# A change to a kernel

A Trainium2 kernel in raw Bass. Each change is traced through the code before it is run; then its result is given, and at the end why.

## The inputs

From the reference program:

~~~python
D_MODEL = 1024
BATCH = 1
SEQ = 256
DEPTH = 2
CTX_LEN = 256
GRID_W = 64
Q_BLOCK = 128
ROPE_THETA = 10000.0
EPS = 1e-6
F_GROUPS = 4
F_GROUP_DIM = 128
F_WIDTH = F_GROUPS * F_GROUP_DIM
MLA_HEADS = 8
MLA_Q_RANK = 256
MLA_KV_RANK = 256
MLA_NOPE_DIM = 64
MLA_ROPE_DIM = 32
MLA_QK_DIM = MLA_NOPE_DIM + MLA_ROPE_DIM
MLA_V_DIM = 64
MLA_WIDTH = MLA_HEADS * MLA_V_DIM
GQA_HEADS = 8
GQA_KV_HEADS = 2
GQA_GROUP = GQA_HEADS // GQA_KV_HEADS
GQA_HEAD_DIM = 64
GQA_WIDTH = GQA_HEADS * GQA_HEAD_DIM
GQA_KV_WIDTH = GQA_KV_HEADS * GQA_HEAD_DIM
N_BRANCHES = 3
D_FF = 4 * D_MODEL
N_MOD = 6
KV_COLS = MLA_KV_RANK + MLA_ROPE_DIM + 2 * GQA_KV_WIDTH
KV_SPLITS = (MLA_KV_RANK, MLA_KV_RANK + MLA_ROPE_DIM, MLA_KV_RANK + MLA_ROPE_DIM + GQA_KV_WIDTH)
REST_SPLITS = (F_WIDTH, F_WIDTH + MLA_Q_RANK, F_WIDTH + MLA_Q_RANK + GQA_WIDTH)
IN_COLS = KV_COLS + F_WIDTH + MLA_Q_RANK + GQA_WIDTH + N_BRANCHES * D_MODEL
D_FF_2 = 2816
NSA_HEADS = 8
NSA_GROUPS = 2
NSA_DH = 64
def setup_inputs(seed=0):
    out = dict(first_inputs(seed))
    for name, value in second_inputs(seed + 1).items():
        if name != "x":
            out[name + "_2"] = value
    return out
def setup_inputs(seed=0):
    import zlib
    import numpy as np
    out = dict(_drawn_inputs(seed))
    spreads = {}
    factors = {'ctx': 6.179,
     'b_ada': 4.541,
     'b_gate': 8.0,
     'mla_q_g': 8.0,
     'mla_kv_g': 8.0,
     'w_uq': 5.197,
     'w_uk': 5.846,
     'gqa_q_g': 8.0,
     'gqa_k_g': 8.0,
     'cmp_pos_k_2': 4.296,
     'gla_a_b_2': 2.969}
    for name, (base, spread) in spreads.items():
        noise = np.random.default_rng([zlib.crc32(name.encode()), seed]).standard_normal(out[name].shape)
        drawn = base * np.exp(spread * noise) if base else spread * noise
        out[name] = __import__('jax').numpy.asarray(drawn.astype(out[name].dtype))
    for name, factor in factors.items():
        out[name] = (out[name] * factor).astype(out[name].dtype)
    return out
~~~

## The kernel

This version passes the check below. Parts that the changes do not touch are left out, as marked.

~~~python
from contextlib import ExitStack, contextmanager
import concourse.bass as bass
from concourse import mybir
F32 = mybir.dt.float32
F32R = mybir.dt.float32r
ALU = mybir.AluOpType
ACT = mybir.ActivationFunctionType
AX = mybir.AxisListType.X
P = 128
D = 1024
KD = D // P
CTX, SEQ = 256, 256
TOK = CTX + SEQ
LAYERS = 2
# ... lines 15 to 17 left out
MODS = 6 * D // P
# ... lines 19 to 29 left out
GH, DV, CHUNK = 4, 256, 64
# ... lines 31 to 33 left out
SLOTS = 4
SLOT = 2048
# ... lines 36 to 42 stand in the diff
    [("b_ada", 96), ("ln1_g", 16), ("ln1_b", 16)],
    [("c_ctx", 8), ("c", 8), ("b_gate", 48), ("ln2_g", 16), ("ln2_b", 16), ("mla_q_g", 4), ("mla_kv_g", 4), ("gqa_q_g", 2),
# ... lines 45 to 48 left out
VEC = {}
# ... lines 50 to 53 left out
        VEC[_name] = (_t, _r, _n)
# ... lines 55 to 67 left out
def shape_constants():
# ... lines 69 to 94 left out
    rows = np.repeat(np.arange(SEQ // grid_w), grid_w).astype(np.float32)
# ... lines 96 to 112 left out
    stat = np.zeros((P, 8))
# ... lines 114 to 127 left out
    def one_hot(dist):
        hot = np.zeros((BUCKETS + 1,) + dist.shape, np.float32)
        b = np.where(dist >= 0, bucket(dist), BUCKETS)
        for k in range(BUCKETS + 1):
            hot[k] = b == k
# ... lines 133 to 141 stand in the diff
        self.regs = []
        self.bank, self.rotating = 0, BANKS
    def value(self, name, off=0, div=1):
        v = (self.count.get(name, 0) + off) // div
        for reg, per in self.regs:
            n = per.get(name, 0)
            assert n % div == 0, (name, n)
            if n:
                v = reg * (n // div) + v
        return v
    def next(self, name, n=1):
        self.count[name] = self.count.get(name, 0) + n
        return self.value(name)
    def take(self):
        b = self.bank
        self.bank = (b + 1) % self.rotating
        return b, self.next(f"bank{b}")
    def rotate(self, n):
        self.bank, self.rotating = 0, n
    def ahead(self):
        return self.bank, self.value(f"bank{self.bank}", 1)
    def again(self, b):
        return b, self.next(f"bank{b}")
# ... lines 165 to 192 left out
        before = dict(self.count)
# ... lines 194 to 201 left out
class Chip:
    def __init__(self, nc, ctx):
# ... lines 204 to 233 left out
        self.bias = hbuf[:, at:at + 2 * P * HEADS].rearrange("p (h u) -> p h u", h=HEADS)
# ... lines 235 to 238 left out
        self.vecT = sb("vecT", len(VEC_TILES) * P)
        self.mods = sb("mods", LAYERS * 2 * MODS)[:, :].rearrange("p (m s) -> p m s", s=2)
        self.silu_c = sb("silu_c", 2 * KD + 30)
# ... lines 242 to 247 left out
        self.mod_rows = [hid_v[:, :], p_cmp[:, :]]
        self.stat = sb("stat", 64)
        self.rstd = sb("rstd", 40)
        self.ps = ctx.enter_context(nc.psum_tensor("ps", [P, BANKS, 512], F32))
        self.panel_landed = [sem(f"panel_landed{s}") for s in range(SLOTS)]
        self.half_ready = [sem(f"half_ready{s}") for s in range(SLOTS)]
        self.hi_ready = [sem(f"hi_ready{s}") for s in range(SLOTS)]
        self.lo_ready = [sem(f"lo_ready{s}") for s in range(SLOTS)]
        self.panel_begun = sem("panel_begun")
        self.bank_done = [sem(f"bank_done{b}") for b in range(BANKS)]
# ... lines 258 to 264 stand in the diff
            "mods_summed", "even_ready", "squared_qk", "normed", "latent_rounded", "rstd_ready", "roped", "row_max", "prob_ready",
# ... lines 266 to 271 left out
    def area(self, at, *dims, rounded=False):
        n = 1
        for d in dims:
            n *= d
        v = (self.arena_r if rounded else self.arena)[:, at:at + n]
        if len(dims) == 1:
            return v
        names = "abcd"[:len(dims)]
        return v.rearrange(f"p ({' '.join(names)}) -> p {' '.join(names)}", **dict(zip(names[1:], dims[1:])))
    def split(self, hi, lo, *dims):
        return self.area(hi, *dims, rounded=True), self.area(lo, *dims, rounded=True)
    def moved(self, result):
        return self.bank_read[result[0]], result[1]
# ... lines 285 to 288 left out
        t, r, _ = VEC[name]
# ... lines 290 to 300 left out
        self.rows = base[:, TOK + 288:TOK + 288 + 9 * nt].rearrange("p (t c) -> p t c", t=nt)
        self.high = rounded[:, TOK + 468:TOK + 468 + 3 * nt].rearrange("p (t c) -> p t c", t=nt)
        self.scales = base[:, TOK + 324:TOK + 324 + 2 * nt].rearrange("p (t c) -> p t c", t=nt)
# ... lines 304 to 307 left out
CKV_HI, CKV_LO, CQ_HI, CQ_LO, VG, KG, QG, DFT1, KR, QR, QN, KN, FIN, OM, VM = (
# ... lines 309 to 322 left out
GATE1, OA_HI, OB_HI, MIXED2, MIXED2_HI = QA, GA, STATE + 1024, VB, RB
# ... lines 324 to 329 stand in the diff
SH1, SC1, G1, SH2, SC2, G2 = (KD * j for j in range(6))
HALVES = [(0, CTX), (CTX, TOK)]
N_VEC = len(VEC)
# ... lines 333 to 337 left out
def units(l):
# ... lines 339 to 345 stand in the diff
AHEAD = (6, 7, 8, 9, 13, 14, 15, 16), (2, 3, 4, 5, 6, 7, 7, 8)
def dft_steps(l):
    todo = [(half, g) for half in ((0, 1) if l == 0 else (1,)) for g in range(4)]
    return {1 + j: u for j, u in enumerate(todo)}
# ... lines 350 to 353 left out
def build(nc, W, out, scratch, copies):
    with ExitStack() as ctx:
        k = Chip(nc, ctx)
        S, ps, area = k.sem, k.ps, k.area
# ... lines 358 to 412 left out
        def modulated(sc, sh, halves):
            return lambda kt: [(slice(*HALVES[s]), k.mods[:, sc + kt, s:s + 1], k.mods[:, sh + kt, s:s + 1])
                               for s in halves]
# ... lines 416 to 423 stand in the diff
        token_ends, ones_r = area(ENDS, TOK, rounded=True), area(ENDS + TOK, P, rounded=True)
# ... lines 425 to 435 left out
        def _(sp):
            T = Tally()
            def slot():
                s, _, n = T.whole_panel() if T.kind(1) == "a" else T.panel()
                if not (isinstance(n, int) and n <= SLOTS):
                    sp.wait_ge(k.panel_begun, n - SLOTS + 1)
                return s
            def load(s, parts):
                for j, (dst, src) in enumerate(parts):
                    last = j == len(parts) - 1
                    sp.dma_start(dst, src).then_inc(
# ... lines 447 to 449 left out
            def rows(w, r0=0, n=None):
                v = w.rearrange("o (k p) n -> p (o k) n", p=P)
                return v if n is None else v[:, r0:r0 + n, :]
            def ada(l, c0):
                s, _, n = T.whole_panel()
                if not (isinstance(n, int) and n <= SLOTS):
                    sp.wait_ge(k.panel_begun, n - SLOTS + 1)
# ... lines 457 to 467 left out
            def early_group(group, landed):
                for v, j in zip(early_panels(group), first[2 * group:2 * group + 2]):
                    sp.dma_start(v, rows(W["w_ada"][0:1])[:, :, j * 256:j * 256 + 256]).then_inc(S[landed], 16)
# ... lines 471 to 493 left out
            for name, (t, r, n) in VEC.items():
# ... lines 495 to 499 left out
                if name in ("gqa_q_g", "gqa_k_g"):
                    for half in range(2):
                        sp.dma_start(vn[r:r + n, t, half * HD:(half + 1) * HD], src).then_inc(S["vec_in"], 16)
                    n_vec += 2
                else:
                    sp.dma_start(vn[r:r + n, t, :], flat.rearrange("(r p) -> r p", p=P)).then_inc(S["vec_in"], 16)
# ... lines 506 to 508 left out
            def modulations(first, n):
                for j in range(first, first + n):
                    ada(j // (MODS // 2), j % (MODS // 2) * 256)
            def project(l):
# ... lines 513 to 520 left out
                if l == 0:
                    sp.dma_start(k.const[:, EARLY:], W["consts"][:, EARLY:NCONST]).then_inc(S["late_const_in"], 16)
                    sp.wait_ge(k.bank_read[BIAS_AT[0]], BIAS_AT[1])
                    sp.dma_start(scratch, k.bias_row).then_inc(S["row_out"], 16)
                    sp.wait_ge(S["row_out"], 16)
# ... lines 526 to 531 left out
                if l == 0:
                    sp.dma_start(copies, scratch.unsqueeze(0).broadcast_to([P, HEADS, 512])).then_inc(S["row_copied"], 16)
# ... lines 534 to 540 left out
                load(s, [(at(s, 1536, 2, 256), rows(W["w_uk"][l:l + 1])[:, :, 0:256])] + [(uqn[:, t], uq[:, t, :, 0:NOPE]) for t in range(2)]
# ... lines 542 to 545 left out
            def feature_rows(name, l):
                rows_of = [W[f"{name}_g"][l:l + 1, :], W[f"{name}_b"][l:l + 1, :], W["minus_ones"]]
# ... lines 548 to 553 stand in the diff
                go = W["w_go"][lay].rearrange("o (a c d) n -> a d (o c) n", a=2, d=HD)
                def gates(g, n):
                    for j in range(2):
                        s = slot()
                        c0 = GATE0 + g * D + n + j * 256
                        load(s, [(at(s, 0, KD, 256), w_in[:, :, c0:c0 + 256])])
                def out_of(name, n):
                    s = slot()
# ... lines 562 to 577 stand in the diff
                    if j == 0:
# ... lines 579 to 585 stand in the diff
                    for j in range(4):
                        s = slot()
                        load(s, [(at(s, 0, KD, 256), rows(W["w1"][lay])[:, :, bass.ds(i * 1024 + j * 256, 256)])])
                if l == 0:
                    with sp.Fori(0, 4) as i, T.loop(i, 4, {"panel": 4}):
# ... lines 591 to 593 left out
                else:
                    sp.wait_ge(S["row_copied"], 16)
# ... lines 596 to 690 left out
        def _(pe):
# ... lines 692 to 762 left out
            def flip(o, src):
                return pe.transpose(o, src, ident)
# ... lines 765 to 848 left out
            def coefficients(cols, sums, scratch, tiles, group=False):
# ... lines 850 to 870 left out
                parts = [bank() for _ in range(3)]
# ... lines 872 to 923 left out
            def rescale(b, at):
                pe.wait_ge(*k.moved((b, T.value(f"bank{b}"))))
# ... lines 926 to 931 stand in the diff
                if before:
                    mods_turned(before, ada["group"] - 1)
                ada["group"] += 1
            def modulated_last():
                mods_turned(ada["rows"], ada["group"] - 1)
                ada["rows"] = None
            def project(l, cols, behind=None):
# ... lines 939 to 945 left out
                else:
# ... lines 947 to 969 left out
                    scales = T.last()
# ... lines 971 to 1042 left out
            def attention(l, cols):
                todo = units(l)
                n = cols.stop - cols.start
                first = None
# ... lines 1047 to 1049 left out
                def scores(kind, half, pair, q):
                    keys = slice(0, HALVES[half][1])
                    qs = slice(HALVES[half][0] + q * P, HALVES[half][0] + q * P + P)
                    bs = []
                    for j in range(4):
                        b, v = T.again(SCORE + j)
                        pe.wait_ge(k.bank_read[b], v - 1)
                        bs.append(b)
                        c, a, at = head_of(pair, j)
                        x, y = (qn[at, c, qs], kn[at, c, keys]) if kind == "m" else (qg[at, c, qs], kg[at, keys])
                        mm = products(ps[:, b, 0:keys.stop], [(x, y)], stop=kind == "g")
                        if kind == "g":
                            mm.then_inc(k.bank_done[b], 1)
                    for j in range(4 if kind == "m" else 0):
                        r0 = HD * (j % 2) + ROPE * (j // 2)
                        rot = slice(r0, r0 + ROPE)
                        products(ps[:, bs[j], 0:keys.stop], [(qr[rot, pair, qs], kr[rot, keys])], start=False) \
                            .then_inc(k.bank_done[bs[j]], 1)
# ... lines 1068 to 1092 left out
                    mm.then_inc(k.bank_done[b], 1)
                dense(2)
# ... lines 1095 to 1104 stand in the diff
                        modulate()
                    if u == LAST[l]:
                        modulated_last()
                    if first:
                        pe.wait_ge(*k.moved(first))
# ... lines 1110 to 1114 left out
                        first = None
                    if u in dft_steps(l):
# ... lines 1117 to 1120 left out
                        for t in range(2):
                            c0 = HALVES[half][0] + t * P
# ... lines 1123 to 1125 left out
                        first = T.last()
# ... lines 1127 to 1137 left out
            def branches(l, cols):
                n = cols.stop - cols.start
                for c in range(2):
                    for g in range(1, 3):
# ... lines 1142 to 1144 left out
                        w = view(panel(), 0, 4, 512)
                        if c == 0:
# ... lines 1147 to 1152 stand in the diff
                done = []
                for j in range(3):
# ... lines 1155 to 1175 left out
            def mlp(l, cols, behind):
# ... lines 1177 to 1201 left out
                bs, part, scale = behind
                two_panels(n, cols, bs, part)
# ... lines 1204 to 1209 stand in the diff
                    for m in tiles:
# ... lines 1211 to 1656 left out
        def _(pool):
# ... lines 1658 to 1663 left out
            def low(halved=False, parts=4):
                s, _, _ = T.panel()
                if halved:
                    pool.wait_ge(k.half_ready[s], T.next(f"half{s}"))
                else:
                    pool.wait_ge(k.hi_ready[s], T.split_rounds(s))
                for c0 in range(0, SLOT, SLOT // parts):
                    if halved and c0 == SLOT // 2:
                        pool.wait_ge(k.hi_ready[s], T.split_rounds(s))
# ... lines 1673 to 1686 stand in the diff
                    low()
            for l in range(LAYERS):
                for j in range(PANELS_2):
                    if j in WHOLE:
                        T.whole_panel()
                    elif j == NARROW:
# ... lines 1693 to 1696 left out
        def _(act):
# ... lines 1698 to 1727 left out
            def modulation(group, row):
                b, v = row or T.take()
                act.wait_ge(k.bank_done[b], v)
                act.activation(k.mod_rows[group % 2], ps[:, b, :], ACT.Copy).then_inc(k.bank_read[b], 1)
# ... lines 1732 to 1921 left out
            def attention(l, cols):
# ... lines 1923 to 1944 left out
                for u in range(len(todo) + 1):
# ... lines 1946 to 1959 left out
                    if second is not None:
# ... lines 1961 to 1963 left out
                        c0 = HALVES[half][0]
# ... lines 1965 to 1971 left out
                    if u in OPENED[l]:
                        for m in (gates, gates + 1):
                            b, v = T.take()
                            act.wait_ge(k.bank_done[b], v)
                            act.activation(mixed[:, m, cols], ps[:, b, 0:n_cols], ACT.Sigmoid,
                                           bias=k.vec("b_gate", l * 3 * KD + m)).then_inc(k.bank_read[b], 1)
# ... lines 1978 to 1991 left out
            def branches(l, cols, attended):
# ... lines 1993 to 1997 left out
                for c in range(2):
                    for g in range(1, 3):
                        for j in range(3):
# ... lines 2001 to 2003 left out
                            for m in (2 * j, 2 * j + 1):
# ... lines 2005 to 2008 left out
                                act.activation(gate(m)[:, cols], ps[:, b, 0:n], ACT.Sigmoid,
                                               bias=k.vec("b_gate", (l * 3 + g) * KD + 4 * c + m)).then_inc(k.bank_read[b], 1)
# ... lines 2011 to 2016 stand in the diff
                    act.wait_ge(k.bank_done[summed[3][0]], summed[3][1])
# ... lines 2018 to 2039 left out
            def mlp(l, cols, behind):
# ... lines 2041 to 2046 left out
                def both_rectified(j):
# ... lines 2048 to 2051 left out
                    for m, (b, _) in enumerate(tiles):
                        used = (b + BANKS - HID_SLOTS) % BANKS
                        act.wait_ge(k.bank_read[used], T.value(f"bank{used}", -1 if used in [t for t, _ in tiles] else 0))
                        act.wait_ge(S["up_summed"], T.next("up_summed"))
                        act.activation(relu(l, j + m), ps[:, b, 0:SEQ], ACT.Relu).then_inc(S["relu_ready"], 1)
                def up(panels=range(4)):
                    for j in panels:
# ... lines 2059 to 2062 left out
                        for m in range(2):
                            used = (T.bank + BANKS - HID_SLOTS) % BANKS
                            act.wait_ge(k.bank_read[used], T.value(f"bank{used}"))
# ... lines 2066 to 2070 left out
                for j in range(4, 8):
# ... lines 2072 to 2075 left out
                    if l == 0:
                        rectified(j, *T.take())
# ... lines 2078 to 2083 stand in the diff
                    up()
                up(range(3))
                split()
                for kt in range(2):
                    used = (T.bank + BANKS - 2 + kt) % BANKS
                    act.wait_ge(k.bank_read[used], T.value(f"bank{used}"))
# ... lines 2090 to 2094 left out
                for kt in range(2, 4 * KD):
                    if kt >= HID_SLOTS:
                        act.wait_ge(S["hid_used"], T.next("hid_used"))
                    else:
                        used = (T.bank + BANKS - HID_SLOTS + kt) % BANKS
                        act.wait_ge(k.bank_read[used], T.value(f"bank{used}"))
# ... lines 2101 to 2366 left out
            def squared_rows(t):
                for n in range(2):
# ... lines 2369 to 2372 left out
                    if n == 0:
                        act.activation(row_means[:, t:t + 1], row_sums[:, 2 * t:2 * t + 1], ACT.Identity, scale=1.0 / D,
                                       bias=eps).then_inc(S["row_means"], 1)
                act.wait_ge(S["row_means"], T.next("row_means"))
                act.activation(row_stds[:, t:t + 1], row_sums[:, 2 * t + 1:2 * t + 2], ACT.Sqrt, scale=1.0 / D,
                               bias=row_means[:, t:t + 1]).then_inc(S["row_stds"], 1)
# ... lines 2379 to 2388 left out
        def _(dve):
# ... lines 2390 to 2397 left out
            dve.memset(k.silu_c[:, :], 0.0).then_inc(S["silu_zero"], 1)
            def modulation(group, b, v, plus_one=False):
# ... lines 2400 to 2402 left out
                bias = k.vecT[:, t * P + r + four.start:t * P + r + four.stop]
                bias, rows = over(bias.unsqueeze(2), [P, 4, 2]), k.stat[:, 48:56].rearrange("p (m s) -> p m s", s=2)
                strips = ps[:, b, :].rearrange("p (m g r) -> p m r g", m=4, g=4)[:, :, 0:2, :]
                dve.tensor_reduce(rows, strips, AX, ALU.add).then_inc(S["mods_summed"], 1)
                dve.wait_ge(S["mods_summed"], T.next("mods_summed"))
                if plus_one:
                    dve.scalar_tensor_tensor(k.mods[:, four, :], rows, 1.0, bias, ALU.add, ALU.add).then_inc(k.bank_read[b], 1)
                    dve.wait_ge(*k.moved((b, v)))
                    return
                dve.tensor_tensor(k.mods[:, four, :], rows, bias, ALU.add).then_inc(k.bank_read[b], 1)
                dve.wait_ge(*k.moved((b, v)))
            def scales(rows, step="dve_step"):
                for sc in rows:
                    ins = dve.tensor_scalar(k.mods[:, sc:sc + KD, :], k.mods[:, sc:sc + KD, :], 1.0, None, ALU.add)
                ins.then_inc(S[step], 1)
                dve.wait_ge(S[step], T.next(step))
            ada = {"group": 0, "turn": False, "done": []}
            def modulate(rows=True):
                if rows:
                    skip(1)
                if ada["turn"]:
                    g = ada["group"] - 1
                    ada["done"].append((FIRST_GROUPS[g] if g < len(FIRST_GROUPS) else g, *T.take()))
                ada["turn"] = rows
                ada["group"] += rows
            def modulations(plus_one=()):
                for group, b, v in ada["done"]:
                    modulation(group, b, v, group in plus_one)
                ada["done"] = []
            def first_norm():
                rows, minus, total, std = area(XN, 4, D), k.stat[:, 0:4], k.stat[:, 12:16], k.stat[:, 8:12]
                for t in range(4):
                    if t % 2 == 0:
                        sem = ("ctx_in", "x_in")[t // 2]
                        dve.wait_ge(S[sem], T.next(sem, 16))
                    dve.tensor_reduce(total[:, t:t + 1], rows[:, t, :], AX, ALU.add).then_inc(S["dve_step"], 1)
                    dve.wait_ge(S["dve_step"], T.next("dve_step"))
                    dve.tensor_scalar(minus[:, t:t + 1], total[:, t:t + 1], -1.0 / D, None, ALU.mult) \
                        .then_inc(S["minus_mean"], 1)
                skip(1)
                def moved(kts):
                    for kt in kts:
                        b, v = T.take()
                        dve.wait_ge(k.bank_done[b], v)
                        dve.tensor_copy(k.xT[:, kt, :], ps[:, b, :]).then_inc(k.bank_read[b], 1)
                moved(range(4))
                dve.wait_ge(S["token_std"], T.next("token_std"))
# ... lines 2450 to 2513 left out
                dve.tensor_copy(scratch.high, coef).then_inc(S["dve_step"], 1)
# ... lines 2515 to 2520 left out
                dve.tensor_copy(high, scales).then_inc(S["dve_step"], 1)
# ... lines 2522 to 2545 left out
                dve.tensor_scalar(means, means, 1.0 / D, None, ALU.mult).then_inc(S["dve_step"], 1)
# ... lines 2547 to 2552 left out
                dve.tensor_scalar(mean_of[4], mean_of[4], -1.0, EPS, ALU.mult, ALU.add).then_inc(S["dve_step"], 1)
# ... lines 2554 to 2592 left out
                    dve.scalar_tensor_tensor(gb, gm, mean_of[0], gb, ALU.mult, ALU.add).then_inc(S["dve_step"], 1)
                    dve.wait_ge(S["dve_step"], T.next("dve_step"))
                    dve.tensor_tensor(q, q, coef[:, :, 7], ALU.add).then_inc(S["dve_step"], 1)
                    dve.wait_ge(S["dve_step"], T.next("dve_step"))
                    dve.wait_ge(S["std_ready"], T.next("std_ready"))
                    dve.scalar_tensor_tensor(tmp[6], std, mean_of[4], gb, ALU.mult, ALU.add).then_inc(S["dve_step"], 1)
                    dve.tensor_tensor(q, q, tmp[5], ALU.subtract).then_inc(S["dve_step"], 1)
                    dve.reciprocal(var, std).then_inc(S["dve_step"], 1)
                    dve.wait_ge(S["dve_step"], T.next("dve_step", 3))
                    dve.tensor_tensor(tmp[6], tmp[6], std, ALU.mult).then_inc(S["dve_step"], 1)
                    dve.scalar_tensor_tensor(coef[:, :, 2], std, mean_of[5], gm, ALU.mult, ALU.add).then_inc(S["dve_step"], 1)
# ... lines 2604 to 2611 left out
                    dve.tensor_tensor(outer, minus_m, minus_m, ALU.mult).then_inc(S["dve_step"], 1)
# ... lines 2613 to 2707 left out
            def attention(l, cols):
# ... lines 2709 to 2713 left out
                def moved(kind, half, pair, q):
                    b, n = out_of
                    dve.wait_ge(k.bank_done[b], n)
                    o = om if kind == "m" else og
                    c0 = HALVES[half][0] + q * P
                    dve.tensor_copy(o[:, 2 * pair:2 * pair + 2, c0:c0 + P], ps[:, b, 0:2 * P].rearrange("p (c q) -> p c q", c=2)) \
                        .then_inc(k.bank_read[b], 1)
# ... lines 2721 to 2754 left out
                for u in range(len(todo) + 1):
# ... lines 2756 to 2774 left out
                    if u in dft_steps(l):
                        b, v = T.take()
                        dve.wait_ge(k.bank_done[b], v)
                        first = ps[:, b, :].rearrange("p (t c) -> p t c", t=2)
# ... lines 2779 to 2800 left out
                    if u > 0:
# ... lines 2802 to 2808 stand in the diff
                    x = k.xT[:, :, cols]
                    dve.tensor_scalar(x, x, ALPHA, None, ALU.mult)
                for part, x_split in zip(branch[1:], branch_split[1:]):
                    dve.wait_ge(S["branch_rounded"], T.next("branch_rounded"))
# ... lines 2813 to 2818 stand in the diff
                        if (c, g) == (1, 2):
                            mixed_low(0, cols)
                            mixed_low(1, cols)
                        for t in range(4):
# ... lines 2823 to 2825 left out
                            dve.wait_ge(*k.moved(((b + 4) % BANKS, T.value(f"bank{(b + 4) % BANKS}"))))
# ... lines 2827 to 2831 left out
                            dve.tensor_tensor(m, m, ps[:, b, 0:n], ALU.add).then_inc(k.bank_read[b], 1)
# ... lines 2833 to 2839 stand in the diff
                dve.tensor_tensor(mixed_split[1][:, two, cols], mixed[:, two, cols], mixed_split[0][:, two, cols],
                                  ALU.subtract).then_inc(S["mixed_split"], 1)
            def residual(tile, b, cols, halves, g):
                for s in halves:
                    c0, c1 = HALVES[s]
                    x = k.xT[:, tile, c0:c1]
                    ins = dve.scalar_tensor_tensor(x, ps[:, b, c0 - cols.start:c1 - cols.start],
# ... lines 2847 to 2849 left out
            for l in range(LAYERS):
# ... lines 2851 to 2888 left out
                bs, parts, scale = coefficients(cols, scratch, 4, group=True)
# ... lines 2890 to 2907 left out
                for j in range(4, 8):
                    if l == 0:
                        squared(j, hid[:, j, :])
                    elif j % 2 == 0:
# ... lines 2912 to 2917 stand in the diff
                        if l == 0:
                            squared(j, outs[j])
                        elif j % 2 == 0:
                            both_squared(j, outs[j:j + 2])
                def low(kt):
                    dve.wait_ge(S["hid_rounded"], T.next("hid_rounded"))
                    dve.tensor_tensor(hid_lo[:, kt, :], hid[:, kt, :], hid_hi[:, kt % HID_SLOTS, :], ALU.subtract) \
                        .then_inc(S["hid_split"], 1)
# ... lines 2926 to 2943 left out
                for m in range(KD):
# ... lines 2945 to 2949 left out
                    if l == 1:
                        b, v = tiles[m]
                        dve.wait_ge(k.bank_done[b], v)
                        dve.scalar_tensor_tensor(y[:, m, :], ps[:, b, LOW], k.mods[:, mod + G2 + m, 1:2], y[:, m, :], ALU.mult,
                                                 ALU.add).then_inc(S["lows_added"], 1)
# ... lines 2955 to 2958 left out
                    if l == 1:
                        dve.wait_ge(S["lows_added"], T.next("lows_added"))
                        dve.scalar_tensor_tensor(y[:, m, :], ps[:, b, MAIN], k.mods[:, mod + G2 + m, 1:2], y[:, m, :], ALU.mult,
                                                 ALU.add).then_inc(k.bank_read[b], 1)
# ... lines 2963 to 2965 left out
                _, parts, scale = behind
# ... lines 2967 to 3009 left out
                dve.tensor_scalar(hi, x, 1.0, None, ALU.mult).then_inc(S["dve_step"], 1)
# ... lines 3011 to 3049 left out
                    dve.tensor_tensor(ps[:, b, 0:SEQ], ps[:, b, 0:SEQ], rstd2, ALU.mult).then_inc(S["dve_step"], 1)
# ... lines 3051 to 3090 left out
                dve.scalar_tensor_tensor(z, z, 0.0, t1, ALU.min, ALU.subtract).then_inc(S["dve_step"], 1)
# ... lines 3092 to 3136 left out
                dve.tensor_reduce(st, pc, AX, ALU.max).then_inc(S["dve_step"], 1)
# ... lines 3138 to 3142 left out
                    dve.tensor_reduce(st, pc, AX, ALU.add).then_inc(S["dve_step"], 1)
# ... lines 3144 to 3146 left out
                    dve.tensor_tensor(st, st, heads3[:, :, :, 0], ALU.mult).then_inc(S["dve_step"], 1)
# ... lines 3148 to 3153 left out
                def moved(u):
                    b, n = out_of[u // 2]
                    dve.wait_ge(k.bank_done[b], n)
                    return dve.tensor_copy(oa[:, u // 2, :], ps[:, b, 0:SEQ]).then_inc(k.bank_read[b], 1)
                def scores(u):
                    c, q = u // 2, u % 2
                    n = (q + 1) * P
                    for a in range(2):
                        b, v = T.take()
                        dve.wait_ge(k.bank_done[b], v)
                        dve.tensor_tensor(prob2[q][:, a], ps[:, b, 0:2 * n].rearrange("p (j t) -> p j t", j=2),
                                          over(k.bias[:, c + 4 * a, 2 * P - n:2 * P].unsqueeze(1), [P, 2, n]),
                                          ALU.add) \
                            .then_inc(k.bank_read[b], 1)
                    dve.wait_ge(*k.moved(T.last()))
                    dve.tensor_reduce(k.stat[:, 16 * q:16 * q + 4].rearrange("p (a j) -> p a j", a=2), prob2[q], AX, ALU.max,
                                      negate=True).then_inc(S["nsa_max"], 1)
# ... lines 3171 to 3177 left out
                    dve.tensor_tensor(two, two, heads3[:, q, c:c + 5:4, 1:3], ALU.mult).then_inc(S["dve_step"], 1)
# ... lines 3179 to 3272 left out
                        dve.tensor_tensor(ps[:, b, 0:SEQ], gate1[:, m, :], ps[:, b, 0:SEQ], ALU.mult).then_inc(S["dve_step"], 1)
# ... lines 3274 to 3326 left out
def kernel(**inputs):
# ... lines 3328 to 3333 left out
    feed, W = {}, {}
    for name, a in arrays.items():
        feed[f"in_{name}"] = a
        W[name] = nc.dram_tensor(f"in_{name}", a.shape, mybir.dt.from_np(a.dtype), kind="ExternalInput").ap()
    out = nc.dram_tensor("out", (1, SEQ, D), F32, kind="ExternalOutput").ap()
    scratch = nc.dram_tensor("bias_by_distance", (HEADS, 512), F32, kind="Internal").ap()
# ... lines 3340 to 3343 left out
~~~

## The check

Each version is built for the chip and then run in the instruction-level simulator with its race detector on. The run must end, and the outputs must be finite and agree with the reference within bounds. A version can fail by a data race, a semaphore race, a deadlock, NaN or inf, wrong values, a read of memory that it has not written, or a refusal by the build. The simulator fills memory that was never written with NaN and refuses most reads of bytes that still belong to an earlier tile.

## Change 1, to the kernel above

~~~diff
--- before.py
+++ after.py
@@ -36,7 +36,7 @@
 ADA_FIRST = 8
 EARLY_ADA = 4
 ADA = LAYERS * MODS // 2
-PANELS_1, PANELS_2 = 168, 107
+PANELS_1, PANELS_2 = 156, 107
 LAND = 192
 BANKS = 8
 VEC_TILES = [
@@ -133,9 +133,10 @@
         return hot
     toeplitz = one_hot(255 - np.arange(512))
     return {"consts": consts, "minus_ones": -np.ones((1, D), np.float32), "bucket_of_distance": toeplitz}
-RING = "a" * (ADA_FIRST - EARLY_ADA) + "d" * 10 + "a" * 14 + "dddd" + "a" * 12 + "d" * 50 \
-    + "d" * 10 + "a" * 8 + "dddd" + "a" * 2 + "d" * 50
-assert len(RING) == PANELS_1 and RING.count("a") == ADA - EARLY_ADA - 2 * LAYERS
+RING = "a" * (ADA_FIRST - EARLY_ADA) + "d" * 10 + "a" * 14 + "dddd" + "a" * 10 + "d" * 50 + "d" * 10 + "dddd" + "d" * 50
+BY_VECTOR, LAST_GROUP = range(17, 23), ADA // 2 - 1
+assert len(RING) == PANELS_1 and RING.count("a") == ADA - EARLY_ADA - 2 * LAYERS - 2 * len(BY_VECTOR)
+SHORT = (*range(28, 32), *range(42, 46), *range(102, 110))
 class Tally:
     def __init__(self):
         self.count = {}
@@ -258,7 +259,7 @@
         self.bank_read = [sem(f"bank_read{b}") for b in range(BANKS)]
         self.sem = {name: sem(name) for name in (
             "act_step", "dve_step",
-            "const_in", "late_const_in", "third_in", "fourth_in", "group_in", "half_shifted", "c_in", "first_vec_in", "vec_in", "ctx_in", "x_in", "minus_mean", "token_squared", "token_std",
+            "const_in", "late_const_in", "third_in", "fourth_in", "group_in", "attention_done", "first_half_in", "second_half_in", "half_summed", "half_shifted", "c_in", "first_vec_in", "vec_in", "ctx_in", "x_in", "minus_mean", "token_squared", "token_std",
             "token_normed", "table_in", "neg_row", "silu_zero", "row_out",
             "row_copied", "bias_in", "gain_rows_in", "rows_summed", "rows_squared", "row_means", "row_stds", "row_rstds", "rows_gained", "first_rows", "last_rows", "out_done",
             "y_ready", "feature_rows_in", "features_rounded", "feature_split", "gains_ready", "shifted", "strips_half", "var_ready", "std_ready", "rows_ready", "squared", "scaled", "h_plain", "h_rounded", "h_ready",
@@ -324,6 +325,7 @@
 ENDS, SCRATCH_Y, NORM_SCRATCH = QN, 12288, 1024
 XN, VN, TABLE, HOT, BIAS_ROW = 0, 4096, 9216, 9344, VM
 SUM_ROWS = 10
+ADA_IN = VG
 SEEN = (2 * P - P - CMP_BLOCK) // CMP_STRIDE + 1
 BIAS_AT = 6, 4
 FIRST_GROUPS = (0, 2, 1, 3)
@@ -339,7 +341,7 @@
     return [(kind, half, pair, q) for kind in "mg" for half in ((0, 1) if l == 0 else (1,)) for pair in range(HEADS // 4)
             for q in range(2)]
 SCORE, FEW = 4, 4
-GROUPS, LAST = ((0, 1, 2, 3, 4, 5, 6, 11, 11, 12, 12, 13, 14), (0, 1, 2, 3, 7)), (15, 8)
+GROUPS, LAST = ((0, 1, 2, 3, 4, 5, 6, 11, 11, 12, 13, 14), ()), (15, None)
 OPENED = (7, 8, 9, 10), (3, 4, 5, 6)
 FOURIER = (15, 16), (7, 8)
 ROUND = 10, 6
@@ -416,8 +418,14 @@
         def early_panels(group):
             two = [v[:, :] for v in k.early[1:3]] if group == 2 else [area(XN + j * SLOT, SLOT) for j in range(2)]
             return [v.rearrange("p (k n) -> p k n", k=KD) for v in two]
+        def gate_bank(T, j):
+            return (T.bank + 2 + j) % BANKS
         def chain_panels():
             return [area(OM + j * SLOT, KD, 256) for j in range(2)]
+        def landed_half(x):
+            return area(ADA_IN + x * SLOT, KD // 2, 4 * P)
+        def products_summed(n):
+            return (area(ADA_IN + 2 * SLOT, 4 * P), area(ADA_IN + 2 * SLOT + 4 * P, 4 * P), *k.mod_rows)[n % 4]
         def norm_scratch(cols, last):
             at_last = area(SCRATCH_Y, NORM_SCRATCH), area(SCRATCH_Y, NORM_SCRATCH, rounded=True)
             return NormScratch(at_last if last else k.beside_h, (cols.stop - cols.start) // P)
@@ -548,6 +556,16 @@
                 for j in range(3):
                     sp.dma_start(k.feature_rows[3 * j:3 * j + 3, :], rows_of[j].broadcast_to([3, D])) \
                         .then_inc(S["feature_rows_in"], 16)
+            def by_halves():
+                n = T.next("by_vector") - 1
+                c0 = (BY_VECTOR[n] - MODS // 4) * 4 * P
+                for x in range(2):
+                    if n == 0 and x == 0:
+                        sp.wait_ge(S["attention_done"], 1)
+                    elif n > 0:
+                        sp.wait_ge(S["half_summed"], KD * (n - 1) + KD // 2 * (x + 1))
+                    sp.dma_start(landed_half(x), rows(W["w_ada"][1:2])[:, KD // 2 * x:KD // 2 * (x + 1), c0:c0 + 4 * P]) \
+                        .then_inc(S[("first_half_in", "second_half_in")[x]], 16)
             def mix_and_mlp(l):
                 lay = slice(l, l + 1)
                 w_in = rows(W["w_in"][lay])
@@ -562,16 +580,21 @@
                     v = at(s, 0, 4, 512)
                     load(s, [(v[HD * a:HD * a + HD], go[a][:, :, n:n + 512]) for a in range(2)]
                          if name == "w_go" else [(v, rows(W[name][lay])[:, :, n:n + 512])])
-                modulations(*((8, 14) if l == 0 else (36, 8)))
+                if l == 0:
+                    modulations(8, 14)
                 for n in (0, 512):
                     gates(0, n)
-                modulations(*((22, 12) if l == 0 else (44, 2)))
+                if l == 0:
+                    modulations(22, 10)
                 for n in (0, 512):
                     out_of("w_fo", n)
                 for n in (0, 512):
                     for g, name in ((1, "w_mo"), (2, "w_go")):
                         gates(g, n)
                         out_of(name, n)
+                        if l == 0 and (g, n) != (2, 512):
+                            for _ in range(2):
+                                by_halves()
                 for j in range(4):
                     s = slot()
                     load(s, [(at(s, 0, KD, 256), rows(W["w_o"][lay])[:, :, 256 * j:256 * j + 256])])
@@ -579,7 +602,7 @@
                         first_out = T.count["panel"]
                 sp.wait_ge(k.panel_begun, first_out)
                 for j, v in enumerate(chain_panels()):
-                    c0 = ((34 if l == 0 else 46) + j) * 256
+                    c0 = ((32 if l == 0 else 46) + j) * 256
                     sp.dma_start(v, rows(W["w_ada"][1:2])[:, :, c0 - MODS * P:c0 - MODS * P + 256]).then_inc(S["group_in"], 16)
                 feature_rows("ln1", l)
                 with sp.Fori(0, 4) as i, T.loop(i, 4, {"panel": 4}):
@@ -926,6 +949,13 @@
                 T.again(b)
                 products(ps[:, b, 0:at.stop - at.start], [(ones_r[32:34, :], token_ends[32:34, at])]) \
                     .then_inc(k.bank_done[b], 1)
+            def sums_turned_of(n, b):
+                T.again(b)
+                pe.wait_ge(k.bank_read[b], T.value(f"bank{b}") - 1)
+                pe.wait_ge(S["half_summed"], T.next("half_summed", KD))
+                for t in range(4):
+                    mm = flip(ps[:, b, t * P:t * P + P], products_summed(n)[:, t * P:t * P + P])
+                mm.then_inc(k.bank_done[b], 1)
             ada = {"rows": None, "group": 0}
             def modulate(landed=None):
                 before, ada["rows"] = ada["rows"], modulation(landed)
@@ -1095,10 +1125,10 @@
                 pe.wait_ge(S["roped"], T.next("roped"))
                 T.rotate(FEW)
                 for u in range(len(todo) + 1):
+                    if u < len(todo):
+                        scores(*todo[u])
                     if u > 0:
                         turned = probabilities_turned(todo[u - 1][1])
-                    if u < len(todo):
-                        scores(*todo[u])
                     if u == 0:
                         fin_in = dense(1)
                     for _ in range(GROUPS[l].count(u)):
@@ -1147,6 +1177,9 @@
                             pe.wait_ge(S["branch_split"], T.next("branch_split"))
                         for m in (0, 2):
                             two_results(n, [tile(w, m + j, branch_split[g], cols) for j in range(2)])
+                        if l == 0 and (c, g) != (1, 2):
+                            for j in range(2):
+                                sums_turned_of(2 * (2 * c + g - 1) + j, gate_bank(T, j))
             def mix_out(cols):
                 n = cols.stop - cols.start
                 scratch = norm_scratch(cols, False)
@@ -1204,6 +1237,7 @@
                 rescale(scale, slice(0, n))
                 up(2)
                 modulated_last()
+                ada["group"] = LAST_GROUP
                 with pe.Fori(0, 3) as i, T.loop(i, 3, {"panel": 4, "tiles": 8}):
                     up(4)
                 def down_halves(tiles, bs, w, kt):
@@ -1673,14 +1707,13 @@
                     part = slice(c0, c0 + SLOT // parts)
                     ins = pool.tensor_tensor(k.ring_lo[s][:, part], k.ring[s][:, part], k.ring_hi[s][:, part], ALU.subtract)
                 ins.then_inc(k.lo_ready[s], 1)
-            unrolled = RING.rindex("a") + 3
-            while unrolled < RING.rindex("a") + 5 or (PANELS_1 - unrolled) % SLOTS:
-                unrolled += 1
+            unrolled = SHORT[-1] + 3
+            assert (PANELS_1 - unrolled) % SLOTS == 0
             for j, kind in enumerate(RING[:unrolled]):
                 if kind == "a":
                     T.whole_panel()
                 else:
-                    low(parts=8 if j > 2 * SLOTS and "a" in RING[j - 4:j] else 4)
+                    low(parts=8 if j in SHORT else 4)
             rest = PANELS_1 - T.count["panel"]
             with pool.Fori(0, rest // SLOTS) as i, T.loop(i, rest // SLOTS, {"panel": SLOTS}):
                 for _ in range(SLOTS):
@@ -2011,6 +2044,9 @@
                         if (c, g) == (1, 2):
                             mixed_half(0, cols, summed)
                         summed = [T.take() for _ in range(4)]
+                        if l == 0 and (c, g) != (1, 2):
+                            for j in range(2):
+                                T.again(gate_bank(T, j))
                 return summed
             def mixed_half(c, cols, summed):
                 for j in range(2 * c, 2 * c + 2):
@@ -2078,6 +2114,7 @@
                     elif j % 2 == 1:
                         both_rectified(j - 1)
                 modulated_last()
+                ada["group"] = LAST_GROUP
                 def rounded(kt):
                     act.activation(hid_hi[:, kt % HID_SLOTS, :], hid[:, kt, :], ACT.Copy).then_inc(S["hid_rounded"], 1)
                 with act.Fori(0, 2) as i, T.loop(i, 2, {"panel": 4, "tiles": 8, **({"up_summed": 8} if l else {})}):
@@ -2802,7 +2839,7 @@
                         out_of = T.take()
                 moved(*todo[-1])
                 T.rotate(BANKS)
-                scales((l * MODS + SC2,) + ((MODS + SC1,) if l == 0 else ()))
+                scales((l * MODS + SC2,) + ((MODS + SC1,) if l == 0 else ()), "attention_done")
             def branches(l, cols):
                 n = cols.stop - cols.start
                 if l == 0:
@@ -2813,6 +2850,9 @@
                     dve.tensor_tensor(x_split[1][:, :, cols], part[:, :, cols], x_split[0][:, :, cols], ALU.subtract) \
                         .then_inc(S["branch_split"], 1)
                 added = {}
+                if l == 0:
+                    for n_th in range(2):
+                        products_added(n_th)
                 for c in range(2):
                     for g in range(1, 3):
                         skip(4)
@@ -2833,7 +2873,38 @@
                             added[4 * c + t] = b, v
                             if (c, g, t) == (1, 2, 2):
                                 mixed_low(2, cols)
+                        if l == 0 and (c, g) != (1, 2):
+                            n_th = 2 * (2 * c + g - 1)
+                            for j in range(2):
+                                summed_columns(n_th + j, gate_bank(T, j))
+                            for j in range(2 if (c, g) != (1, 1) else 0):
+                                products_added(n_th + 2 + j)
                 mixed_low(3, cols)
+            def products_added(n):
+                total = products_summed(n)
+                for kt in range(KD):
+                    x = kt // (KD // 2)
+                    if kt % (KD // 2) == 0:
+                        landed = ("first_half_in", "second_half_in")[x]
+                        dve.wait_ge(S[landed], T.next(landed, 16))
+                    w, scale = landed_half(x)[:, kt % (KD // 2), :], k.silu_c[:, 2 * kt + 1:2 * kt + 2]
+                    if kt == 0:
+                        dve.tensor_scalar(total, w, scale, None, ALU.mult).then_inc(S["half_summed"], 1)
+                    else:
+                        dve.wait_ge(S["half_summed"], T.value("half_summed"))
+                        dve.scalar_tensor_tensor(total, w, scale, total, ALU.mult, ALU.add).then_inc(S["half_summed"], 1)
+                    T.next("half_summed")
+            def summed_columns(n, b):
+                t, r, _ = VEC["b_ada"]
+                first = 4 * BY_VECTOR[n]
+                bias = k.vecT[:, t * P + r + first:t * P + r + first + 4]
+                columns = k.stat[:, 48:52]
+                b, v = T.again(b)
+                dve.wait_ge(k.bank_done[b], v)
+                dve.tensor_reduce(columns, ps[:, b, :].rearrange("p (m r) -> p m r", m=4), AX, ALU.add).then_inc(S["mods_summed"], 1)
+                dve.wait_ge(S["mods_summed"], T.next("mods_summed"))
+                dve.tensor_tensor(k.mods[:, first:first + 4, 1], columns, bias, ALU.add).then_inc(k.bank_read[b], 1)
+                dve.wait_ge(*k.moved((b, v)))
             def mixed_low(j, cols):
                 two = slice(2 * j, 2 * j + 2)
                 dve.wait_ge(S["mixed_rounded"], T.next("mixed_rounded"))
@@ -2912,6 +2983,7 @@
                         both_squared(j, [hid[:, j + m, :] for m in range(2)])
                 modulate(rows=False)
                 modulations()
+                ada["group"] = LAST_GROUP
                 with dve.Fori(0, 2) as i, T.loop(i, 2, {"tiles": 8, "relu_ready": 8, **({"up_low_moved": 8} if l else {})}):
                     outs = [hid[:, bass.ds(i * 8 + (8 + j), 1), :].rearrange("p o n -> p (o n)") for j in range(8)]
                     for j in range(8):
~~~

### Trace

1. The hunks, in order.
 - `PANELS_1` goes from 168 to 156.
 - `RING` is shortened. `BY_VECTOR` = 17..22, `LAST_GROUP` and `SHORT` are new.
 - New semaphores: `attention_done`, `first_half_in`, `second_half_in`, `half_summed`.
 - `ADA_IN = VG` reuses arena columns.
 - `GROUPS`/`LAST` lose one layer-0 entry and all layer-1 entries.
 - New helpers: `gate_bank`, `landed_half`, `products_summed` (two arena buffers plus the two `mod_rows`).
 - SP gains `by_halves`, with changed `modulations` and chain offsets.
 - PE gains `sums_turned_of`, moves `scores` before `probabilities_turned`, and sets the group to `LAST_GROUP`.
 - Pool's unroll count and `parts` change.
 - ACT gains two `T.again` calls and the group assignment.
 - DVE gains `products_added` and `summed_columns`, and `scales` steps on `attention_done`.

2. Do the panel counts agree? The ring is 4+10+14+4+10+50+10+4+50 = 156. Its "a" count is 28, and `ADA - EARLY_ADA - 2*LAYERS - 2*6` = 48-4-4-12 = 28. The `dddd` after 14 "a" is 28..31, the first d's after 10 "a" are 42..45, and the last `dddd` is 102..105, so `SHORT` stays in range. `unrolled` = 109+3 = 112, and 156-112 = 44 = 11*4. Both assertions hold.

3. Does every modulation group appear once? Layer 0 streams panels 8..21 and 22..31, which are groups 4..15. That is 12 groups against 12 entries in `GROUPS[0]`. The chain panels 32, 33 are group 16. `BY_VECTOR` covers 17..22, and layer 1's chain 46, 47 is group 23. PE's count reaches 16 and the chain raises it to 17. `modulated_last` uses 16, and then the counter is set to 23 on PE, ACT and DVE alike. `LAST[1]` = None never equals u, and there is no pending row there. Closed.

4. `by_halves` addresses: n=0 gives c0 = (17-12)*512 = 2560, and n=5 gives 5120..5632 of 6144. It is called for (1,0), (2,0), (1,512), twice each, so six times. `landed_half` is [128, 4, 512] = 2048 columns, matching its source. Each DMA semaphore gets 16 per half. The next DMA on it is issued only after `half_summed` reaches 8(n-1)+4(x+1), when DVE has already waited on the earlier landing. First trip: x=0 waits `attention_done` >= 1, and x=1 follows it in SP's order. Middle, n=3: 20, then 24. Last, n=5: 36, then 40. These are the fourth and eighth multiply of panel n-1. Overwriting a landed half is ordered.

5. Can SP, DVE and PE block each other? DVE sets `attention_done` before `products_added(0)`, and SP needs only that for n=0. `by_halves(1)` needs DVE's panel 0 only. `by_halves(2)` stands behind the `w_go` load, whose slot needs `w_mo` begun by PE. PE needs `branch_split`, which DVE issues before `products_added(0)`. DVE's `products_added(2)` comes after `summed_columns(0)` and `(1)`, which need PE's turn after `w_mo`. For panel 4, SP needs `half_summed` 28 and 32, both from panel 3, and its `w_mo` slot needs `w_go` begun. PE reaches that after bank reads that DVE has already made. No cycle in the printed waits.

6. Buffer rotation: panel 4 rewrites buffer 0 after `summed_columns(0)` waited on `bank_done`, so PE's four flips of buffer 0 are over. Panels 2 and 3 write `mod_rows`. Their last attention use is group 15, whose bank DVE must have read before the `MODS + SC1` scaling (columns 56..63, groups 14 and 15). Closed for the attention groups.

7. Banks: each (c, g) takes four gate and four result banks, so `T.bank` returns to its start b. `gate_bank` names b+2 and b+3, gate banks that ACT has read. PE's `again` raises the count and waits `bank_read` >= count-1. DVE's `again` waits `bank_done` at the same count and then increments `bank_read`. ACT's two `again` calls keep its tally equal. On the last trip (1,2) none of the three engines does it. PSUM collisions are excluded by these waits.

8. Arithmetic: DVE's `scale` is `silu_c[:, 2*kt+1]`, a [P,1] fp32 operand. `total` accumulates eight terms, each waiting on `T.value("half_summed")`, so the read-after-write that the Trainium skill's VectorE page warns about is guarded. The transpose and reduction over r then sum partitions, and the bias columns start at 4*17 = 68. The operands are one PSUM input or SBUF only, so they are legal. Freedom of VG's columns rests on left-out addresses.

9. Moving `scores` before `probabilities_turned`: score banks 4..7 are held with `T.again` and wait `bank_read` of unit u-1. The turned banks rotate over 0..3, so the tallies keep their order. Does ACT's write of unit u's probabilities rely on scores(u) following turned(u-1) on PE? ACT's lines and the probability buffer are left out, so this is open.

10. What do the new writers cover in `mods`? The layout is `"p (m s) -> p m s", s=2`. The old `modulation` writes `k.mods[:, four, :]`, both s. The new one writes `k.mods[:, first:first + 4, 1]`, only s=1. For columns 68..91, s=0 no longer has a printed writer: layer 1 has no streamed groups, and the two chain groups cover 64..67 and 92..95.

11. Is s=0 of those columns read? Layer-1 consumers of the MLP gate use `1:2`. However, `scales((l * MODS + SC2,) + ...)` still runs for l=1. SC2 = 32, so sc = 80, and the instruction is `dve.tensor_scalar(k.mods[:, sc:sc + KD, :], k.mods[:, sc:sc + KD, :], 1.0, None, ALU.add)`. It reads columns 80..87 with both s. Groups 20 and 21 (n=3 and 4) wrote s=1 only.

12. Could something else have filled them? `mods` is its own `sb("mods", ...)` tensor, so no arena traffic lands there. The printed memset covers `silu_c` only, and the diff adds none. Eight lines at the start of the DVE block are left out. Before the change every column was written in full, so a clear there would have had no use. On the printed lines, s=0 holds the NaN fill, and NaN + 1.0 writes NaN back to `mods`.

13. Does it reach the output? The printed layer-1 MLP reads s=1, so the result itself may be finite. The NaN still appears in an executed instruction on the way, on every schedule.

14. Weighing: the counts, waits, banks and arithmetic of the new path close. The reordered scores stay open, as a possible race only. The certain finding is the layer-1 `scales` over the unwritten context column of groups 20 and 21. The forecast is NaN on the way, met at the end of layer 1's attention, with the remaining doubt on left-out initialisation and on whether an unused NaN is refused.

Verdict before the run: it produces NaN or inf (chance of passing: 36 in 100).

### Result

The version read memory that it had not written, or went out of bounds.

~~~text
RuntimeError: Attempt to read data for sbuf tensor mods (id: 27) accessed memory that's partially uninitialized
~~~

## Trying a fix

Steps 10 to 12 found it: `mods` is "partially uninitialized" because `summed_columns` fills only s=1 of columns 68..91, while layer 1's `scales` reads 80..87 with both s. The repair confines that scaling to the sequence half; layer 0 keeps both.

~~~diff
--- before.py
+++ after.py
@@ -2449,7 +2449,7 @@
                 dve.tensor_tensor(k.mods[:, four, :], rows, bias, ALU.add).then_inc(k.bank_read[b], 1)
                 dve.wait_ge(*k.moved((b, v)))
-            def scales(rows, step="dve_step"):
+            def scales(rows, step="dve_step", halves=slice(0, 2)):
                 for sc in rows:
-                    ins = dve.tensor_scalar(k.mods[:, sc:sc + KD, :], k.mods[:, sc:sc + KD, :], 1.0, None, ALU.add)
+                    ins = dve.tensor_scalar(k.mods[:, sc:sc + KD, halves], k.mods[:, sc:sc + KD, halves], 1.0, None, ALU.add)
                 ins.then_inc(S[step], 1)
                 dve.wait_ge(S[step], T.next(step))
@@ -2840,5 +2840,5 @@
                 moved(*todo[-1])
                 T.rotate(BANKS)
-                scales((l * MODS + SC2,) + ((MODS + SC1,) if l == 0 else ()), "attention_done")
+                scales((l * MODS + SC2,) + ((MODS + SC1,) if l == 0 else ()), "attention_done", slice(l, 2))
             def branches(l, cols):
                 n = cols.stop - cols.start
~~~

Layer 1 now scales only s=1, which groups 20 and 21 write; layer 0 still scales both halves, and no semaphore count or storage changes. The printed layer-1 consumers take `1:2`. A left-out one that spans both s would raise the same message again. The reordered scores and the reuse of VG's columns also rest on left-out lines, so a race or a wrong value may have been hidden. Chance of passing: 77 in 100.

The patched version passed the check.

The pass confirms that layer 1's read of s=0 in `scales` was the refused one; the patched version was not run on a chip. The patch cures the fault: the needless read and write are gone, no order is added and nothing is given up. No other printed place needs mending. "The printed layer-1 consumers take `1:2`" is too wide: `modulated` takes `s:s + 1` for the halves it is given.

## Why change 1 failed

The deciding rule is that a VectorE read of SBUF bytes which nothing has written is refused; the check states it and the message applies it. In the kernel before the change, `modulation` wrote `k.mods[:, four, :]`, both s, and so protected the same line in `scales`.

By the code, only the checker objects. Each element gets 1.0 added independently, the printed layer-1 uses of the gate take `1:2`, and the patched version never fills s=0 of these columns. A chip would turn stale bytes into other unused bytes (not run).

The trace in hindsight. The cause was right, the manner not: the read itself was refused, so no NaN was reported. Steps 10 and 11 decided it, and their column numbers recount correctly.

Step 12's "NaN + 1.0 writes NaN back to `mods`" and step 13's "NaN still appears in an executed instruction" are false: the run stops at the read. Step 8's "eight terms, each waiting" is false: `kt == 0` has no `half_summed` wait, so seven of the eight do.

Step 12's doubt about an initialisation in left-out lines is settled: none covered all the bytes that `scales` read. Step 9's reordered scores and step 8's VG columns rested on left-out lines; the patched version keeps both, which clears them in the simulator only.

To carry over. When a change makes a producer write only part of what its predecessor wrote, check every remaining reader's slice against the new writes, in-place updates of unused parts included. In this simulator a VectorE read of unwritten SBUF bytes is refused at the read, even if the result is never used.
